# A change to a kernel

A Trainium2 kernel in raw Bass. Each change is traced through the code before it is run; then its result is given, and at the end why.

## The inputs

From the reference program:

~~~python
D_MODEL = 1024
BATCH = 1
SEQ = 256
DEPTH = 2
PLE_DIM = 256
N_EVEN = (DEPTH + 1) // 2
N_ODD = DEPTH // 2
SSD_HEADS = 16
SSD_HEAD_DIM = 64
SSD_INNER = SSD_HEADS * SSD_HEAD_DIM
SSD_GROUPS = 2
SSD_HPG = SSD_HEADS // SSD_GROUPS
SSD_STATE = 128
SSD_CONV = 4
SSD_CHUNK = 128
SSD_XBC = SSD_INNER + 2 * SSD_GROUPS * SSD_STATE
SC_DIM = 1024
SC_CONV = 3
MIX_IN = SSD_INNER + SSD_XBC + SSD_HEADS + 3 * SC_DIM
MIX_OUT = SSD_INNER + SC_DIM
ATTN_HEADS = 16
ATTN_KV_HEADS = 4
ATTN_GROUP = ATTN_HEADS // ATTN_KV_HEADS
ATTN_HEAD_DIM = 64
WINDOW = 128
ATTN_BLOCK = 128
QKV_DIM = (ATTN_HEADS + 2 * ATTN_KV_HEADS) * ATTN_HEAD_DIM
D_FF = ((8 * D_MODEL + 3 * 256 - 1) // (3 * 256)) * 256
ALPHA = (2 * DEPTH) ** 0.25
BETA = (8 * DEPTH) ** -0.25
LN_EPS = 1e-5
RMS_EPS = 1e-5
DEPTH_2 = 1
CHUNK = 64
D_MIX = D_MODEL
HEAD_DIM = 64
D_RWKV = D_MIX // 2
D_SB = D_MIX - D_RWKV
H_RWKV = D_RWKV // HEAD_DIM
H_SB = D_SB // HEAD_DIM
DECAY_LORA = 64
ICLR_LORA = 64
VRES_LORA = 32
def setup_inputs(seed=0):
    out = dict(first_inputs(seed))
    for name, value in second_inputs(seed + 1).items():
        if name != "x":
            out[name + "_2"] = value
    for name, value in third_inputs(seed + 2).items():
        if name != "x":
            out[name + "_3"] = value
    return out
def setup_inputs(seed=0):
    import zlib
    import numpy as np
    out = dict(_drawn_inputs(seed))
    spreads = {}
    factors = {'ssd_conv_b': 6.449,
     'ssd_d': 3.119,
     'ssd_norm_w': 8.0,
     'b_qkv': 5.614,
     'attn_sinks': 8.0,
     'b_o': 3.273,
     'b_ple_gate': 6.59,
     'norm1_g_2': 5.566,
     'norm2_g_2': 18.833,
     'decay_up_2': 4.528,
     'iclr_a0_2': 7.187,
     'k_k_2': 53.048,
     'k_a_2': 3.154,
     'lnx_w_2': 64.0,
     'lnx_b_2': 64.0,
     'q_norm_g_2': 33.081,
     'k_norm_g_2': 45.304,
     'sb_out_g_2': 54.048,
     'router_b_2': 53.896,
     'exp_b1_2': 41.088,
     'exp_b2_2': 64.0,
     'b_ada_3': 4.96,
     'g_pre_3': 3.423,
     'g_post_3': 37.76,
     'g_q_lat_3': 24.439,
     'g_kv_lat_3': 16.622,
     'b_merge_3': 64.0}
    for name, (base, spread) in spreads.items():
        noise = np.random.default_rng([zlib.crc32(name.encode()), seed]).standard_normal(out[name].shape)
        drawn = base * np.exp(spread * noise) if base else spread * noise
        out[name] = jnp.asarray(drawn.astype(out[name].dtype))
    for name, factor in factors.items():
        out[name] = (out[name] * factor).astype(out[name].dtype)
    return out
~~~

## The kernel

This version passes the check below. Parts that the changes do not touch are left out, as marked.

~~~python
import numpy as np
from contextlib import ExitStack
import concourse.bass as bass
from concourse import mybir
F32 = mybir.dt.float32
I32 = mybir.dt.int32
BF16 = mybir.dt.bfloat16
U32 = mybir.dt.uint32
ALU = mybir.AluOpType
ACT = mybir.ActivationFunctionType
AX = mybir.AxisListType.X
P = 128
TOK = 256
NB = TOK // P
D = 1024
DT = D // P
# ... lines 17 to 54 left out
    at, out = 0, {}
# ... lines 56 to 110 left out
        self.sem, self.base, self.raised = sem, 0, 0
    def at(self, n):
        return self.base + n
# ... lines 114 to 118 left out
    def close(self, n):
        self.base += n
class Core:
# ... lines 122 to 129 left out
        self.ps = ctx.enter_context(nc.psum_tensor("ps", [P, 8, 512], F32))
# ... lines 131 to 142 left out
        self.rstd, self.gain = self.sb("norm_rstd", [P, TOK]), self.sb("norm_gain", [P, DT])
        small = self.sb("modulations", [P, 48 + 24])
        self.mod2, self.mod3 = small[:, 0:48], small[:, 48:72]
        self.stream, self.issued, self.used = panels_in_turn(STREAM_1), 0, 0
# ... lines 147 to 152 left out
        at, n = self.v_at[name]
        return self.vec[0:parts, at + i:at + i + 1]
    def vs(self, name):
        at, n = self.v_at[name]
        return self.vec[:, at:at + n]
    def m(self, name, i=0, w=None):
        at, n = self.m_at[name]
# ... lines 160 to 165 left out
    def link(self, which, eng):
        sig = self.chain[which]
        def link(ins):
            sig.base += 1
            ins.then_inc(sig.sem, 1)
            eng.wait_ge(sig.sem, sig.base)
        return link
# ... lines 173 to 188 left out
class NormTail:
    def __init__(self, core, out, src, gain, shift):
        self.core, self.out, self.src, self.gain, self.shift_of = core, out, src, gain, shift
        self.scaled, self.ready = core.sem_g, core.sem_h
# ... lines 193 to 202 left out
    def shift(self, act):
# ... lines 204 to 206 left out
    def wait(self, pe, k):
        pe.wait_ge(self.ready.sem, self.ready.at(k + 1))
    def close(self):
        self.scaled.close(DT)
        self.ready.close(DT)
# ... lines 212 to 237 left out
def linear(core, name, src, tiles, head=None, act_work=None, pool_work=None, source=None, sync_work=None, weave=None, banks=4, seven=None):
# ... lines 239 to 270 left out
    def wait_tile(eng, i):
        which, n = order[i]
        eng.wait_ge(evac[which].sem, evac[which].at(n))
    core.wait_tile = wait_tile
# ... lines 275 to 282 left out
    with core.block() as block:
# ... lines 284 to 338 left out
        def evacuations(eng, which):
            link = core.link(which, eng)
            woven = weave.on(which, eng)
            for i, (e, take, after) in enumerate(tiles):
# ... lines 343 to 361 left out
                if e == which:
                    if fast[q]:
                        f = fast_panels.index(last_panel[q])
                        eng.wait_ge(seven.combined.sem, seven.combined.at(f + 1))
                        part = seven.tile(f, c)
                    else:
# ... lines 368 to 371 left out
                        part = core.ps[:, bank_of[n, c], 0:TOK]
                    take(eng, part).then_inc(evac[which].sem, 1)
                    if after is not None:
                        after(eng, link, wait_tile)
# ... lines 376 to 406 left out
    core.used = mine[-1] + 1
# ... lines 408 to 414 left out
class SevenProducts:
# ... lines 416 to 421 left out
    def __init__(self, core, s, parts, signals):
        def sb(name, shape):
            return s.enter_context(core.nc.sbuf_tensor("seven_" + name, shape, F32))
        self.core, self.names, self.groups = core, tuple(parts), {}
        self.first_pair, self.moving_of, self.keepers = {}, {}, {}
        for name, (first, moving, keeper, groups) in parts.items():
            self.first_pair[name], self.moving_of[name], self.keepers[name] = first, moving, keeper
            for k0, n in groups.items():
                self.groups[name, k0] = n
        self.weights = sb("weights", [P, self.BUFFERS, 3, KG // 2, P])
# ... lines 432 to 437 stand in the diff
        return self.stage[:, n % 2, c * TOK:c * TOK + TOK]
    def wait(self, pe, product, f, name, j, k0):
        if product in self.SUMMED:
            pe.wait_ge(self.summed.sem, self.summed.at(4 * f + self.SUMMED[product]))
        if product in self.TURNED and j == self.first_pair[name]:
            pe.wait_ge(self.turned.sem, self.turned.at(4 * self.groups[name, k0] + self.TURNED[product]))
# ... lines 444 to 447 left out
        at = tile[0] * PANEL + tile[1] * P
# ... lines 449 to 451 left out
            return self.moving_of[name](product, k0, p)
        k, b = {1: (p, 0), 2: (half + p, 0), 3: (half + p, 1)}[product]
        return source(k0 + k)[:, b * P:b * P + P]
# ... lines 455 to 460 stand in the diff
        w = core.ring[:, slot, 0:kn * PANEL].rearrange("p (h k c n) -> p h k c n", h=2, c=2, n=P)
        a11, a12, a21, a22 = w[:, 0, :, 0, :], w[:, 1, :, 0, :], w[:, 0, :, 1, :], w[:, 1, :, 1, :]
        s1, s2, s4 = (self.weights[:, f % self.BUFFERS, n, 0:kn // 2, :] for n in range(3))
        pool.tensor_tensor(s1, a21, a22, ALU.add).then_inc(summed.sem, 1)
        pool.tensor_tensor(a21, a11, a21, ALU.subtract).then_inc(summed.sem, 1)
        pool.wait_ge(summed.sem, summed.at(4 * f + 1))
        pool.tensor_tensor(s2, s1, a11, ALU.subtract).then_inc(summed.sem, 1)
        pool.wait_ge(summed.sem, summed.at(4 * f + 3))
        pool.tensor_tensor(s4, a12, s2, ALU.subtract).then_inc(summed.sem, 1)
# ... lines 470 to 478 left out
    def copy_first(self, act, n, one):
        if n >= 1:
            act.wait_ge(self.combined.sem, self.combined.at(n))
        act.activation(self.part[:, 0:P], one, ACT.Copy).then_inc(self.copied.sem, 1)
    def combine_first(self, dve, link, n, one):
        part = self.part
# ... lines 485 to 489 left out
    def combine_rest(self, dve, n, two):
        dve.tensor_tensor(self.stage[:, n % 2, 0:3 * P], self.part[:, :], two[:, 0:3 * P], ALU.add).then_inc(self.combined.sem, 1)
# ... lines 492 to 495 left out
    def close(self, panels):
        self.summed.close(4 * panels)
        self.turned.close(4 * len(self.groups))
        self.copied.close(panels)
        self.combined.close(panels)
# ... lines 501 to 509 left out
def bcast(ap, shape):
    return ap.to_broadcast(shape)
def copy_tiles(core, dst, eng="act", func=None, bias=None, scale=1.0):
# ... lines 513 to 519 left out
class Loaded:
    def __init__(self, sig):
        self.sig = sig
    def wait(self, pe, k):
        if k == 0:
            pe.wait_ge(self.sig.sem, self.sig.at(16))
# ... lines 526 to 529 left out
    def shift(self, act):
# ... lines 531 to 535 left out
    def close(self):
        pass
class RmsNorm(NormTail):
    def __init__(self, core, out, g, scale, shift):
# ... lines 540 to 542 left out
        self.squared, self.var, self.rooted, self.summed, self.inverse = core.sem_a, core.sem_b, core.sem_c, core.sem_d, core.sem_e
    def sums(self, pe):
        core = self.core
        for k in range(DT):
            pe.wait_ge(self.squared.sem, self.squared.at(k + 1))
            mm = pe.matmul(core.ps[:, 4, 0:TOK], core.m("ones"), self.out[:, k, :], start=(k == 0), stop=(k == DT - 1))
        mm.then_inc(self.summed.sem, 1)
    def squares(self, act):
        core = self.core
        core.load_table(act, ACT.Sqrt)
        for k in range(DT):
            act.activation(self.out[:, k, :], core.x[:, k, :], ACT.Square).then_inc(self.squared.sem, 1)
        act.wait_ge(self.var.sem, self.var.at(1))
        act.activation(core.rstd[:, :], core.rstd[:, :], ACT.Sqrt).then_inc(self.rooted.sem, 1)
    def root(self, dve):
        core = self.core
        dve.scalar_tensor_tensor(out=core.gain[:, :], in0=self.one_less, scalar=1.0, in1=self.g, op0=ALU.add, op1=ALU.mult)
        dve.wait_ge(self.summed.sem, self.summed.at(1))
# ... lines 561 to 564 left out
    def close(self):
        super().close()
        self.squared.close(DT)
        for sig in (self.var, self.rooted, self.summed, self.inverse):
            sig.close(1)
def ssd_layer(core, run, s):
    nc, ps = core.nc, core.ps
# ... lines 572 to 584 left out
    xd, sq, rstd = xbc, z, seg
    (dt_done, decay_done, dte_ready, conv_done, silu_done, small_turned, cols_copied, x_turned, x_taken, btok_ready, xde_ready,
     cbm_ready, state_summed, state_ready, bc_ready, seg_ready, exp_ready, w_ready, y_ready, y_taken, gated, squared,
     squares_summed, var_ready, root_ready, scaled) = core.shared[:26]
# ... lines 589 to 592 left out
    def conv(link, dve, dst, src, w, n, bias=None):
# ... lines 594 to 612 left out
    for t in range(DT):
# ... lines 614 to 616 left out
        def after(e, link, wait_tile, t=t):
# ... lines 618 to 646 left out
        link = core.link("act", act)
# ... lines 648 to 668 left out
        link(dve.scalar_tensor_tensor(out=dt[:, :], in0=dt[:, :], scalar=0.0, in1=ab[:, :], op0=ALU.max, op1=ALU.add))
        link(dve.tensor_scalar(ab[:, :], dt[:, :], acc[:, 0:1], -1.0, ALU.mult, ALU.mult))
        for c in range(NB):
            link(dve.tensor_tensor_scan(acs[:, c * P:c * P + P], core.m("ones")[0:16, :],
                                        ab[:, c * P:c * P + P], 0.0, ALU.mult, ALU.add))
# ... lines 674 to 751 left out
        for part in range(3):
# ... lines 753 to 786 left out
    def vector(dve):
        link = core.link("dve", dve)
# ... lines 789 to 803 left out
        dve.tensor_tensor(cbm[:, :, :], ps[:, 5, :].rearrange("p (a b) -> p a b", b=P),
                          bcast(core.m("tri_le").unsqueeze(1), [P, 4, P]), ALU.mult).then_inc(cbm_ready.sem, 1)
# ... lines 806 to 857 left out
        for t in range(DT):
            dve.wait_ge(gated.sem, gated.at(t + 1))
            dve.scalar_tensor_tensor(out=xd[:, t, :], in0=xd[:, t, :], scalar=core.v("ssd_norm", t),
                                     in1=rstd[:, t // 4, :], op0=ALU.mult, op1=ALU.mult).then_inc(scaled.sem, 1)
# ... lines 862 to 876 left out
    def xd_ready(pe, k):
        pe.wait_ge(scaled.sem, scaled.at(k + 1))
    def close():
        for sig, n in ((acs_split, 1), (x_loaded, 16), (dtw_loaded, 16), (vec_loaded, 16), (mat_loaded, 16), (core.sem_e, 1)):
            sig.close(n)
        for sig, n in zip(core.shared, (1, 1, 1, XBC_T, 3, 1, 1, NB, NB, 1, 1, 1, 1, 1, *(SSD_HEADS,) * 5, DT, DT, DT, 1, 1, 1, DT, 1, 1)):
            sig.close(n)
# ... lines 884 to 886 left out
class LayerNorm:
    def __init__(self, core, run, n, g, b, first, alpha, split, fill):
        self.core, self.run, self.n, self.first, self.alpha, self.fill = core, run, n, first, alpha, fill
        self.g, self.b = g, b
        names = ("csummed", "centered", "squared", "mean", "power", "offset", "var", "rooted", "inverse", "moved", "scaled", "ready",
# ... lines 892 to 902 stand in the diff
        self.wait(pe, "ready", k + 1)
    def tile(self, m):
        def take(e, p):
            x = self.core.x[:, m, :]
            if m < 6 and self.alpha != 1.0 and not self.split:
                return e.scalar_tensor_tensor(out=x, in0=x, scalar=self.alpha, in1=p, op0=ALU.mult, op1=ALU.add)
            return e.tensor_tensor(x, x, p, ALU.add)
        return ("dve", take, None)
    def keep(self, dve, j, k0, part):
        x = self.core.x[:, 2 * j:2 * j + 2, :]
        if k0 == 0 and j < 3:
            return dve.scalar_tensor_tensor(out=x, in0=x, scalar=self.alpha, in1=part, op0=ALU.mult, op1=ALU.add)
        return dve.tensor_tensor(x, x, part, ALU.add)
    def tensor(self, pe):
        core, ps, x, sq, ones = self.core, self.core.ps, self.core.x, self.run.sq, self.core.m("ones")
        yield self.first + 5
# ... lines 919 to 924 stand in the diff
        pe.matmul(ps[:, 5, 0:TOK], ones, self.run.shift[:, :], start=True, stop=False)
        self.wait(pe, "squared", 3)
        pe.matmul(ps[:, 5, 0:TOK], ones, sq[:, 6, :], start=False, stop=False)
        self.fill(pe, 1)
        core.wait_tile(pe, self.first + 7)
        pe.matmul(ps[:, 4, TOK:], ones, x[:, 7, :], start=False, stop=True).then_inc(*self.inc("mean"))
        self.wait(pe, "squared", 4)
        pe.matmul(ps[:, 5, 0:TOK], ones, sq[:, 7, :], start=False, stop=True).then_inc(*self.inc("power"))
        self.fill(pe, 4)
    def scalar(self, act):
        core, x, sq = self.core, self.core.x, self.run.sq
        yield self.first + 5
        core.load_table(act, ACT.Sqrt)
        for i in range(2):
            self.wait(act, "centered", i + 1)
            act.activation(sq[:, 3 * i:3 * i + 3, :], x[:, 3 * i:3 * i + 3, :], ACT.Square).then_inc(*self.inc("squared"))
        for t in (6, 7):
            yield self.first + t
            core.wait_tile(act, self.first + t)
            act.activation(sq[:, t, :], x[:, t, :], ACT.Square).then_inc(*self.inc("squared"))
        self.wait(act, "var", 1)
        act.activation(core.rstd[:, :], core.rstd[:, :], ACT.Sqrt, bias=self.run.eps[:, :]).then_inc(*self.inc("rooted"))
# ... lines 947 to 982 stand in the diff
                                      op1=ALU.mult))
        self.wait(dve, "power", 1)
        dve.scalar_tensor_tensor(out=rstd[:, :], in0=ps[:, 5, 0:TOK], scalar=1.0 / D, in1=run.shift[:, :], op0=ALU.mult,
                                 op1=ALU.add).then_inc(*self.inc("var"))
        link(dve.tensor_tensor(x[:, 0:4, :], x[:, 0:4, :], across(run.offset, 4), ALU.add))
        self.wait(dve, "rooted", 1)
        dve.reciprocal(rstd[:, :], rstd[:, :]).then_inc(*self.inc("inverse"))
        self.wait(dve, "inverse", 1)
        for k in range(DT):
            if k == 4:
                self.wait(dve, "moved", 1)
            dve.scalar_tensor_tensor(out=x[:, k, :], in0=x[:, k, :], scalar=self.g(k), in1=rstd[:, :], op0=ALU.mult,
                                     op1=ALU.mult).then_inc(*self.inc("scaled"))
    def gpsimd(self, pool):
        x = self.core.x
        yield self.first + 7
        self.wait(pool, "squared", 4)
        self.wait(pool, "offset", 1)
        pool.tensor_tensor(x[:, 4:8, :], x[:, 4:8, :], bcast(self.run.offset[:, :].unsqueeze(1), [P, 4, TOK]),
                           ALU.add).then_inc(*self.inc("moved"))
class LeadingNorm:
    def __init__(self, core, run, first):
        self.core, self.run, self.first = core, run, first
        self.squared, self.var, self.rooted, self.summed, self.inverse = core.sem_a, core.sem_b, core.sem_c, core.sem_d, core.sem_e
    def tensor(self, pe):
        core = self.core
        for m in range(DT):
            yield min(self.first + m + 1, self.first + DT - 1)
            pe.wait_ge(self.squared.sem, self.squared.at(m + 1))
            mm = pe.matmul(core.ps[:, 4, 0:TOK], core.m("ones"), self.run.sq[:, m, :], start=(m == 0), stop=(m == DT - 1))
        mm.then_inc(self.summed.sem, 1)
    def scalar(self, act):
        yield self.first - 1
        self.core.load_table(act, ACT.Sqrt)
        for m in range(DT):
            yield self.first + m
            act.wait_ge(self.run.x_added.sem, self.run.x_added.at(DT + m + 1))
            act.activation(self.run.sq[:, m, :], self.core.x[:, m, :], ACT.Square).then_inc(self.squared.sem, 1)
        act.wait_ge(self.var.sem, self.var.at(1))
        act.activation(self.core.rstd[:, :], self.core.rstd[:, :], ACT.Sqrt).then_inc(self.rooted.sem, 1)
    def vector(self, dve):
        core = self.core
        yield self.first - 1
        dve.scalar_tensor_tensor(out=core.gain[:, :], in0=core.mod2[:, 8:16], scalar=1.0, in1=core.vs("norm1"), op0=ALU.add, op1=ALU.mult)
        yield self.first + DT - 1
        dve.wait_ge(self.summed.sem, self.summed.at(1))
        dve.tensor_scalar(core.rstd[:, :], core.ps[:, 4, 0:TOK], 1.0 / D, RMS_EPS, ALU.mult, ALU.add).then_inc(self.var.sem, 1)
        dve.wait_ge(self.rooted.sem, self.rooted.at(1))
        dve.reciprocal(core.rstd[:, :], core.rstd[:, :]).then_inc(self.inverse.sem, 1)
    def close(self):
        self.squared.close(DT)
        for sig in (self.var, self.rooted, self.summed, self.inverse):
            sig.close(1)
ADA_BANK = 3
class Modulations:
    def __init__(self, core, run):
        self.core, self.run = core, run
# ... lines 1040 to 1042 left out
        core = self.core
        i, w = next_panel(core, pe)
        name, j = core.stream[i][0:2]
        which = 0 if name == "ada2" else 1
# ... lines 1047 to 1054 left out
    def fill(self, pe, n):
        for _ in range(n):
            self.step(pe)
    def finish(self, n, name, out, bias, slot):
        core, ps, rows = self.core, self.core.ps, self.run.rows
        half = out.shape[-1] // 2
        def vector(dve):
            yield slot
            dve.wait_ge(core.panel_used.sem, core.panel_used.at(self.last[name] + 1))
            dve.tensor_copy(rows[:, :], ps[:, ADA_BANK, 0:PANEL]).then_inc(self.rows_ready.sem, 1)
            yield slot + 2
            dve.wait_ge(self.folded.sem, self.folded.at(n + 1))
            for c in range(2):
                dve.tensor_tensor(out[:, c::2], ps[:, ADA_BANK, PANEL + c * 32:PANEL + c * 32 + half], bias[:, c::2], ALU.add)
# ... lines 1069 to 1076 left out
class PairedAttention:
# ... lines 1078 to 1080 left out
        self.core, self.prob, self.pt, self.st, self.mask = core, prob, pt, st, mask
        names = ("scored", "largest", "shifted", "exped", "summed_up", "inverted", "normed", "turned", "copied", "weighed", "stored")
        self.sem = dict(zip(names, signals))
    def wait(self, eng, name, n):
        eng.wait_ge(self.sem[name].sem, self.sem[name].at(n))
    def inc(self, name):
        return self.sem[name].sem, 1
    def close(self, pairs):
        for name, sig in self.sem.items():
            sig.close(2 * pairs if name in ("scored", "largest") else pairs)
    def scores(self, pe, p):
        ps, S, W = self.core.ps, self.SCORE_AT, self.W
# ... lines 1093 to 1105 left out
        ps, ident = self.core.ps, self.core.m("ident")
# ... lines 1107 to 1115 left out
        ps, pt, T, W = self.core.ps, self.pt, self.TURN_AT, self.W
# ... lines 1117 to 1124 left out
    def shift(self, dve, p):
# ... lines 1126 to 1143 left out
    def normalise(self, dve, p):
# ... lines 1145 to 1151 left out
        for b, (lo, hi) in enumerate(self.SPANS):
            part = pr[:, :, lo:hi]
# ... lines 1154 to 1175 left out
class WindowAttention(PairedAttention):
    def __init__(self, core, run):
        super().__init__(core, core.shared[42:53], run.prob, run.att_pt, run.st, "band")
        self.run = run
# ... lines 1180 to 1201 left out
    def tensor(self, pe):
        ps, fill = self.core.ps, self.run.modulations.fill
# ... lines 1204 to 1238 left out
    def vector(self, dve):
        core = self.core
        yield QKV0 + 5
        self.shift(dve, 0)
        yield QKV0 + 6
        self.shift(dve, 1)
        self.normalise(dve, 0)
        for p in range(8):
            yield min(QKV0 + 8 + p, QKV0 + 11)
            if p >= 1:
                self.store(dve, p - 1)
            if p + 2 < 8:
                self.shift(dve, p + 2)
            if p == 3:
                dve.wait_ge(core.panel_used.sem, core.panel_used.at(self.run.last_qkv + 1))
            if p >= 3:
                for m in {3: (0, 1), 4: (2, 3), 5: (4, 5), 6: (6, 7)}.get(p, ()):
                    dve.tensor_scalar(core.x[:, m, :], core.x[:, m, :], ALPHA, core.v("b_o", m), ALU.mult,
                                      ALU.add).then_inc(self.run.residual_ready.sem, 1)
            if p + 1 < 8:
                self.normalise(dve, p + 1)
        self.store(dve, 7)
        dve.wait_ge(self.run.residual_ready.sem, self.run.residual_ready.at(DT))
# ... lines 1262 to 1264 left out
        self.core, self.bias = core, bias
# ... lines 1266 to 1283 left out
    def vector(self, dve):
        E, bias, rest = N_EXPERTS, self.bias, self.rest
        yield UP0 + 10
        dve.wait_ge(self.cast.sem, self.cast.at(1))
        dve.tensor_tensor(rest[:, :], rest[:, :], bias[:, :], ALU.subtract).then_inc(self.left.sem, 1)
        yield UP0 + 18
        dve.wait_ge(self.cast.sem, self.cast.at(2))
        dve.tensor_tensor(rest[2 * E:, :], rest[2 * E:, :], bias[2 * E:, :], ALU.subtract).then_inc(self.left.sem, 1)
    def close(self):
        for sig, n in ((self.loaded, 16 * BIAS_PARTS), (self.cast, 2), (self.left, 2)):
            sig.close(n)
# ... lines 1295 to 1303 left out
        at, total = offsets(sizes)
# ... lines 1305 to 1326 left out
        self.sq, self.shift, self.offset = sb("ln_sq", [P, DT, TOK]), sb("ln_shift", [P, TOK]), sb("ln_offset", [P, TOK])
        self.eps, self.rows = sb("ln_eps", [P, 1]), sb("ada_rows", [P, PANEL])
        self.p_in = sb("ple_in", [P, DEPTH, 2, TOK])
        core.cond = sb("cond", [P, 2, DT, 63])
# ... lines 1331 to 1336 left out
        def gate(e, ps, j=j):
            return e.activation(h[:, j, :], ps, ACT.Silu)
        def up(e, ps, j=j):
# ... lines 1340 to 1343 left out
def embedding_tiles(core, run, layer, first):
# ... lines 1345 to 1347 left out
    for m in range(DT):
        def take(e, ps, m=m):
            core.wait_tile(e, first + m)
            return e.tensor_tensor(gate[:, m, :], gate[:, m, :], ps, ALU.mult)
        def after(e, link, wait_tile, m=m):
            wait_tile(e, first + DT + m)
            e.tensor_tensor(x[:, m, :], x[:, m, :], gate[:, m, :], ALU.add).then_inc(run.x_added.sem, 1)
        tiles.append(("dve", take, after))
    return tiles
def first_block(core, bias):
    nc = core.nc
    with ExitStack() as s:
        run = FirstRun(core, s)
        parts_of_bias = BiasParts(core, s, bias)
        run.modulations = mods = Modulations(core, run)
        ssd_tiles, ssd, (y_sc, xd), xd_ready, loads, ssd_close = ssd_layer(core, run, s)
        norms = [LayerNorm(core, run, n, (lambda k, l=l, g=g: core.v(g, l * DT + k)), (lambda k, l=l, b=b: core.v(b, l * DT + k)), first,
                           alpha, split, mods.fill)
# ... lines 1366 to 1371 stand in the diff
            return ("act", lambda e, p: e.activation(run.qkv[:, m, :], p, ACT.Identity, bias=core.v("b_qkv", m)), None)
        def attended(m):
            which, add, _ = norms[2].tile(m)
            def take(e, p):
# ... lines 1376 to 1378 left out
        tiles = ssd_tiles + [norms[0].tile(m) for m in range(DT)]
        tiles += ffn_tiles(core, run, UP0) + [norms[1].tile(m) for m in range(DT)] + embedding_tiles(core, run, 0, PG0)
        tiles += [qkv_tile(m) for m in qkv_bias] + [attended(m) for m in range(DT)]
        tiles += ffn_tiles(core, run, UP1) + [norms[3].tile(m) for m in range(DT)] + embedding_tiles(core, run, 1, PG1)
# ... lines 1383 to 1416 left out
                return run.ffn_h[:, k0 + p, P:TOK]
            return h_turned[:, {5: 0, 6: 1, 4: 2}[product], k0 // 2 + p, :]
        parts_fast = {}
        for n, name in enumerate(("ffn_up0", "ffn_dn0", "ffn_up1", "ffn_dn1")):
# ... lines 1421 to 1426 stand in the diff
                norm.wait(dve, "ready", DT)
                seven.turn(dve, 4 * layer, core.x[:, 0:4, :], core.x[:, 4:8, :], *(x_turned[:, i, :, :] for i in (0, 2, 1, 3)))
            return program
        def turn_h(layer, first):
# ... lines 1431 to 1443 left out
        linear(core, parts, None, tiles, head=head, act_work=more_loads, pool_work=clear, banks=3,
               source=Loaded(core.sem_f), seven=seven,
               weave=Weave((*pe_ssd, *(n.tensor for n in norms), window.tensor, modulation_rest, *(f[0] for f in finishes), leading.tensor),
                           (*act_ssd, *(n.scalar for n in norms), parts_of_bias.scalar, window.scalar, leading.scalar),
                           (*dve_ssd, *(n.vector for n in norms), *turns, parts_of_bias.vector, window.vector, *(f[1] for f in finishes), leading.vector),
                           (*pool_ssd, *(n.gpsimd for n in norms))))
        ssd_close()
# ... lines 1451 to 1457 stand in the diff
            sig.close(n)
class Mixer2:
    def __init__(self, core, s, y):
        nc = core.nc
# ... lines 1462 to 1466 left out
        at, total = offsets(sizes)
        arena = s.enter_context(nc.sbuf_tensor("mix2_arena", [P, total], F32))
        def view(name, pattern=None, first=0, length=None, **dims):
            lo = at[name][0] + first
            part = arena[:, lo:lo + (length or at[name][1] - first)]
# ... lines 1472 to 1484 left out
        self.mm = view("mm", "p (n i j t) -> p n i j t", i=2, j=2, t=C)
# ... lines 1486 to 1493 left out
        self.y_sq = view("mm", first=0, length=1024, **tiles)
# ... lines 1495 to 1497 left out
        self.sq = y
# ... lines 1499 to 1504 left out
def rwkv_programs(core, b2):
    ps = core.ps
# ... lines 1507 to 1522 left out
    sem = {n: reused[i] if i < len(reused) else core.counter("rwkv_" + n) for i, n in enumerate(names)}
    b2.rwkv_signals, b2.y_done = sem.values(), sem["y_done"]
    b2.rounds_copied = sem["copied"]
    def wait(eng, name, n):
        eng.wait_ge(sem[name].sem, sem[name].at(n))
    def inc(name):
        return sem[name].up()
# ... lines 1530 to 1540 left out
    def tensor(pe):
# ... lines 1542 to 1675 left out
        def each(b):
# ... lines 1677 to 1843 left out
    def vector(dve):
        link = core.link("dve", dve)
        both = core.m("lt64", 0, 2 * C)
        def shift(t):
# ... lines 1848 to 1859 left out
            dve.tensor_tensor(en[:, t, :], kk[:, t, :], kk[:, t, :], ALU.mult).then_inc(*inc("squared"))
# ... lines 1861 to 2018 left out
def stick_programs(core, b2):
    ps, ident = core.ps, core.m("ident")
    H, W, T4 = 8, 3 * P, 4
    q, k, v = (b2.qkv[:, 4 * i:4 * i + 4, :] for i in range(3))
    sq, lg, ln, vt, comp = b2.sq, b2.lg, b2.ln, b2.stick_vt, b2.qk_comp
# ... lines 2024 to 2030 left out
    sem = dict(zip(names, core.shared))
    b2.qk_var, opened = core.shared[len(names):len(names) + 2]
    def wait(eng, name, n):
        eng.wait_ge(sem[name].sem, sem[name].at(n))
    def inc(name):
        return sem[name].sem, 1
# ... lines 2037 to 2143 left out
        link = core.link("dve", dve)
# ... lines 2145 to 2201 left out
def mixers(core, y, scale1, shift1, halves):
    with ExitStack() as s:
        b2 = Mixer2(core, s, y)
        rwkv, stick = rwkv_programs(core, b2), stick_programs(core, b2)
        norm = NormTail(core, b2.h, core.x, lambda k: core.gain[:, k:k + 1], lambda k: shift1[:, k:k + 1])
# ... lines 2207 to 2214 left out
        for sig in b2.rwkv_signals:
            sig.settle()
        for sig, n in zip(core.shared, (2, 1, 1, 1, 1, 2, 2, 2, 8, 8, 8, 8, 8, 8, 8, 8, 8, 8, 8, 4, 1, 1, 1, 1, 1, 1, 1, 8)):
# ... lines 2218 to 2221 left out
        self.core, self.y = core, y
# ... lines 2223 to 2241 left out
        core, x = self.core, self.core.x
# ... lines 2243 to 2279 left out
        self.core, self.sq = core, sq
        self.squared, self.var, self.rooted, self.summed, self.inverse, self.kept = (
            core.sem_a, core.sem_b, core.sem_c, core.sem_d, core.sem_e, core.sem_f)
    def weights(self, dve):
        core = self.core
# ... lines 2285 to 2290 left out
        core = self.core
# ... lines 2292 to 2298 left out
        core = self.core
# ... lines 2300 to 2304 left out
        core = self.core
# ... lines 2306 to 2309 left out
    def close(self):
        self.squared.close(DT)
        self.kept.close(DT)
        for sig in (self.var, self.rooted, self.summed, self.inverse):
            sig.close(1)
class LoopChain:
    def __init__(self, sig, eng, u, per_turn):
        self.sig, self.eng, self.u, self.per_turn, self.n = sig, eng, u, per_turn, 0
# ... lines 2318 to 2323 left out
def mixture_of_experts(core, h, norm, bias, ring, rw):
    nc, ps = core.nc, core.ps
    E, S = N_EXPERTS, UNIT
    X = UNITS - E
    ident = core.m("ident")
    with ExitStack() as s:
# ... lines 2330 to 2392 left out
        def add(dve, u):
            for n, (q, i) in enumerate(((0, 0), (0, 1), (1, 0), (1, 1))):
                part = acc[:, 4 * i + 2 * q:4 * i + 2 * q + 2, :]
# ... lines 2396 to 2520 left out
                    link(dve.tensor_tensor_scan(cum[:, :], core.m("ones")[:, 0:E], more[:, :], 0.0, ALU.mult, ALU.add))
# ... lines 2522 to 2555 left out
        with core.block() as block:
# ... lines 2557 to 2587 left out
            def _(pe):
                n = pair_count(pe)
                with pe.Fori(0, n) as v:
                    for odd in range(2):
                        u = v * 2 + odd
                        def panel(j):
                            if j % 2 == 0:
                                sig = ring.loaded_at(j // 2, odd)
# ... lines 2596 to 2653 left out
            def _(dve):
# ... lines 2655 to 2680 left out
                for i, (q, half) in enumerate(((0, 0), (0, 1), (1, 0), (1, 1))):
                    first = 4 * half + 2 * q
                    part = acc[:, first:first + 2, :]
# ... lines 2684 to 2694 left out
        self.core = core
# ... lines 2696 to 2713 left out
        core = self.core
# ... lines 2715 to 2722 left out
def moe_layer(core, h, bias, ring, rw):
    mod = core.mod2
    norm = RmsNorm(core, h, core.vs("norm2"), mod[:, 32:40], mod[:, 24:32])
# ... lines 2726 to 2731 left out
    core.stream, core.issued, core.used = panels_in_turn(stream), 0, 0
    core.turn = 0
# ... lines 2734 to 2752 left out
        self.part = sb("part", [P, 2, TOK])
# ... lines 2754 to 2761 left out
def projections(core, b3):
    ps, ident = core.ps, core.m("ident")
    lat, z, mb, q, kv, merge, part, vt = b3.lat, b3.z, b3.mb, b3.q, b3.kv, b3.merge, b3.part, b3.vt
    names = ("squared", "lat_summed", "lat_var", "lat_root", "lat_inverse", "lat_scaled", "angles_done", "sines_done", "swapped", "taken",
             "roped", "keyed", "v_turned", "v_copied", "biases_ready")
    sem = dict(zip(names, core.shared))
    b3.sem = sem
    def wait(eng, name, n):
        eng.wait_ge(sem[name].sem, sem[name].at(n))
    def inc(name):
        return sem[name].sem, 1
# ... lines 2773 to 2835 left out
    def vector(dve):
        link = core.link("dve", dve)
        gate = core.mod3[:, 16:24]
        dve.tensor_scalar(b3.half_bias[:, :], core.vs("b_merge"), 0.5, None, ALU.mult)
        dve.scalar_tensor_tensor(out=b3.gg[:, :], in0=gate, scalar=0.5, in1=core.vs("g_post"), op0=ALU.mult,
                                 op1=ALU.mult).then_inc(*inc("biases_ready"))
        dve.wait_ge(core.const_loaded.sem, core.const_loaded.at(16))
        link(dve.tensor_copy(b3.pos[:, :], b3.pos_int[:, :]))
        rope_angles(dve, link, core, b3)
        dve.sem_inc(*inc("angles_done"))
        yield 5
        wait(dve, "lat_summed", 1)
        rs = b3.lat_rs
        for i, width in enumerate((2 * P, P)):
            ins = dve.tensor_scalar(rs[:, i * TOK:i * TOK + TOK], ps[:, 4, i * TOK:i * TOK + TOK], 1.0 / width, RMS_EPS, ALU.mult, ALU.add)
        ins.then_inc(*inc("lat_var"))
        yield 6
        wait(dve, "lat_root", 1)
        dve.reciprocal(rs[:, :], rs[:, :]).then_inc(*inc("lat_inverse"))
        wait(dve, "lat_inverse", 1)
        for k in range(3):
            g, i = (core.v("g_q_lat", k), 0) if k < 2 else (core.v("g_kv_lat"), 1)
            dve.scalar_tensor_tensor(out=lat[:, k, :], in0=lat[:, k, :], scalar=g, in1=rs[:, i * TOK:i * TOK + TOK], op0=ALU.mult,
                                     op1=ALU.mult).then_inc(*inc("lat_scaled"))
        for i, t in enumerate(tiles):
            yield rope_slot[i]
            if i == 0:
                wait(dve, "sines_done", 1)
            sin, cos = sine(i)
            wait(dve, "swapped", i + 1)
            dve.tensor_tensor(part[:, i % 2, :], ps[:, bank(i), 0:TOK], sin, ALU.mult).then_inc(*inc("taken"))
            link(dve.tensor_tensor(t, t, cos, ALU.mult))
            wait(dve, "taken", i + 1)
            dve.tensor_tensor(t, t, part[:, i % 2, :], ALU.add).then_inc(*inc("roped"))
# ... lines 2870 to 2875 left out
    def close():
        for name, n in zip(names, (1, 1, 1, 1, 1, 3, 1, 1, MLA_ROPES + MB_ROPES, MLA_ROPES + MB_ROPES, MLA_ROPES + MB_ROPES, DT, 4, 4, 1)):
            sem[name].close(n)
# ... lines 2879 to 2891 left out
def paired_attention(core, b3):
    ps, ident = core.ps, core.m("ident")
# ... lines 2894 to 2896 left out
    sem = dict(zip(names, core.shared[15:]))
# ... lines 2898 to 2902 left out
    def wait(eng, name, n):
        eng.wait_ge(sem[name].sem, sem[name].at(n))
    def inc(name):
        return sem[name].sem, 1
# ... lines 2907 to 2955 left out
    def vector(dve):
        def shift(p):
            pr, t = prob[:, p % 2], st[:, p % 2]
            wait(dve, "scored", 2 * p + 2)
            if p >= 2:
                wait(dve, "turned", p - 1)
            dve.scalar_tensor_tensor(out=pr, in0=ps[:, SCORE_AT:SCORE_AT + 2, 0:W], scalar=96 ** -0.5 if p < MLA else HD ** -0.5,
                                     in1=bcast(core.m("causal", 0, W).unsqueeze(1), [P, 2, W]), op0=ALU.mult,
                                     op1=ALU.add).then_inc(largest.sem, 1)
            largest.base += 1
            dve.wait_ge(largest.sem, largest.base)
            for b, (lo, hi) in enumerate(spans):
                x = dve.tensor_reduce(t[:, 0, 2 * b:2 * b + 2], pr[:, :, lo:hi], AX, ALU.max)
            x.then_inc(largest.sem, 1)
            largest.base += 1
            dve.wait_ge(largest.sem, largest.base)
            dve.tensor_scalar(t[:, 1, :], t[:, 0, :], -1.0, None, ALU.mult).then_inc(*inc("shifted"))
        def normalise(p):
            pr, t = prob[:, p % 2], st[:, p % 2]
            wait(dve, "exped", p + 1)
            dve.reciprocal(t[:, 3, :], t[:, 2, :]).then_inc(*inc("inverted"))
            wait(dve, "inverted", p + 1)
            lo, hi = spans[1]
            for e in range(2):
                x = dve.tensor_scalar(pr[:, e, lo:hi], pr[:, e, lo:hi], t[:, 3, 2 + e:3 + e], None, ALU.mult)
            x.then_inc(*inc("normed_late"))
        def store(p):
            wait(dve, "summed", p + 1)
            o, z = (t[:, p, :].rearrange("p (b n) -> p b n", n=P) for t in (b3.o, b3.z))
            dve.tensor_tensor(o, ps[:, TURN_AT:TURN_AT + 2, W:W + P], z, ALU.mult).then_inc(*inc("stored"))
        steps = sorted([(SCORE[p], 1, p, shift) for p in range(PAIRS)] + [(SCORE[p], 2, p, normalise) for p in range(PAIRS)] + [
            (WEIGH[p], 0, p, store) for p in range(PAIRS)], key=lambda x: x[:2])
        for slot, _, p, step in steps:
            yield slot
            step(p)
# ... lines 2991 to 3016 left out
    def close():
        for name in names:
            sem[name].close(2 * PAIRS if name == "scored" else PAIRS)
    b3.stored = sem["stored"]
    return tensor, scalar, vector, close
def last_norm(core, b3, first):
    ps, x = core.ps, core.x
    out, sq, rs = b3.out, b3.out_sq, core.rstd
    squared, var, root, summed, inverse, added = core.sem_a, core.sem_b, core.sem_c, core.sem_d, core.sem_e, core.sem_f
# ... lines 3026 to 3041 left out
    def vector(dve):
        yield first + DT - 1
        dve.wait_ge(summed.sem, summed.at(1))
        dve.tensor_scalar(rs[:, :], ps[:, 4, 0:TOK], 1.0 / D, RMS_EPS, ALU.mult, ALU.add).then_inc(var.sem, 1)
        dve.wait_ge(root.sem, root.at(1))
        dve.reciprocal(rs[:, :], rs[:, :]).then_inc(inverse.sem, 1)
        dve.wait_ge(inverse.sem, inverse.at(1))
        link = core.link("dve", dve)
        for half in range(2):
            part = slice(4 * half, 4 * half + 4)
            link(dve.tensor_tensor(out[:, part, :], out[:, part, :], bcast(rs[:, :].unsqueeze(1), [P, 4, TOK]), ALU.mult))
            dve.tensor_tensor(x[:, part, :], x[:, part, :], out[:, part, :], ALU.add).then_inc(added.sem, 1)
    return tensor, scalar, vector
def third_block(core):
    nc, x = core.nc, core.x
    with ExitStack() as s:
        b3 = Block3(core, s)
        lat, z, mb, q, kv, merge, o, y, out, h = b3.lat, b3.z, b3.mb, b3.q, b3.kv, b3.merge, b3.o, b3.y, b3.out, b3.h
        shift = core.mod3[:, 0:8]
        norm = NormTail(core, h, x, lambda k: core.gain[:, k:k + 1], lambda k: shift[:, k:k + 1])
# ... lines 3062 to 3070 left out
        def moba_out(m):
# ... lines 3072 to 3074 left out
            def after(e, link, wait_tile):
# ... lines 3076 to 3090 left out
        pe_work, act_work, dve_work, pool_work, close = projections(core, b3)
        def wait(eng, name, n):
            eng.wait_ge(b3.sem[name].sem, b3.sem[name].at(n))
        b3.wait = wait
# ... lines 3095 to 3111 left out
        linear(core, sources, None, tiles, source=norm, act_work=positions, banks=3,
               weave=Weave((*pe_work, pe_att, outputs, pe_last), (act_work, act_att, merge_biases, act_last),
                           (dve_work, dve_att, dve_last), (pool_work,)))
        close()
        close_att()
        for sig, n in ((core.sem_a, DT), (core.sem_b, 1), (core.sem_c, 1), (core.sem_d, 1), (core.sem_e, 1), (core.sem_f, 2), (y_ready, DT)):
# ... lines 3118 to 3227 left out
~~~

## The check

Each version is built for the chip and then run in the instruction-level simulator with its race detector on. The run must end, and the outputs must be finite and agree with the reference within bounds. A version can fail by a data race, a semaphore race, a deadlock, NaN or inf, wrong values, a read of memory that it has not written, or a refusal by the build. The simulator fills memory that was never written with NaN and refuses most reads of bytes that still belong to an earlier tile.

## Change 1, to the kernel above

~~~diff
--- before.py
+++ after.py
@@ -432,6 +432,7 @@
         self.stage, self.part = sb("stage", [P, 2, 2 * TOK]), sb("part", [P, 3 * P])
         self.second = sb("second", [P, P])
         self.summed, self.turned, self.copied, self.combined = signals
+        self.quiet = {}
     def takes(self, name, j):
         return name in self.first_pair and j >= self.first_pair[name]
     def tile(self, n, c):
@@ -455,6 +456,8 @@
     def sums(self, pool, f, i, fast_panels):
         core, summed = self.core, self.summed
         slot, kn = i % RING, core.stream[i][3]
+        if core.stream[i][0:2] in self.quiet:
+            self.quiet[core.stream[i][0:2]](pool)
         pool.wait_ge(core.panel_loaded[slot].sem, core.panel_loaded[slot].at(16 * (i // RING + 1)))
         if f >= self.BUFFERS:
             pool.wait_ge(core.panel_used.sem, core.panel_used.at(fast_panels[f - self.BUFFERS] + 1))
@@ -892,11 +895,13 @@
                  "x_added_up", "squares_added_up")
         self.sem = dict(zip(names, (*core.shared[28:40], *core.shared[61:63])))
         self.split = split
+        self.added_before = 0
         self.each = dict(csummed=1, centered=2, squared=4, mean=1, power=1, offset=1, var=1, rooted=1, inverse=1, moved=1, scaled=DT, ready=DT, x_added_up=2,
                          squares_added_up=1)
     def wait(self, eng, name, i):
         sig = self.sem[name]
-        eng.wait_ge(sig.sem, sig.at(self.n * self.each[name] + i))
+        before = self.added_before if name == "x_added_up" else self.n * self.each[name]
+        eng.wait_ge(sig.sem, sig.at(before + i))
     def inc(self, name):
         return self.sem[name].sem, 1
     def hook(self, pe, k):
@@ -919,6 +924,21 @@
         self.wait(pe, "x_added_up", 1)
         pe.matmul(ps[:, 4, 0:TOK], ones, self.run.offset[:, :], start=True, stop=True).then_inc(*self.inc("csummed"))
         yield self.first + 7
+        if self.split:
+            self.wait(pe, "centered", 2)
+            for t in range(4, 8):
+                if t >= 6:
+                    core.wait_tile(pe, self.first + t)
+                mm = pe.matmul(ps[:, 4, TOK:], ones, x[:, t, :], start=(t == 4), stop=(t == 7))
+            mm.then_inc(*self.inc("mean"))
+            self.wait(pe, "squares_added_up", 1)
+            pe.matmul(ps[:, 5, 0:TOK], ones, self.run.shift[:, :], start=True, stop=False)
+            for t in (6, 7):
+                self.wait(pe, "squared", t - 3)
+                mm = pe.matmul(ps[:, 5, 0:TOK], ones, sq[:, t, :], start=False, stop=(t == 7))
+            mm.then_inc(*self.inc("power"))
+            self.fill(pe, 5)
+            return
         self.wait(pe, "x_added_up", 2)
         pe.matmul(ps[:, 4, TOK:], ones, self.run.offset[:, :], start=True, stop=False)
         self.wait(pe, "squares_added_up", 1)
@@ -947,36 +967,47 @@
         for k in range(DT):
             self.wait(act, "scaled", k + 1)
             act.activation(x[:, k, :], x[:, k, :], ACT.Identity, bias=self.b(k)).then_inc(*self.inc("ready"))
-    def vector(self, dve):
-        core, ps, x, run, rstd = self.core, self.core.ps, self.core.x, self.run, self.core.rstd
-        link = core.link("dve", dve)
-        def across(t, n):
-            return bcast(t[:, :].unsqueeze(1), [P, n, TOK])
-        for t in range(1, 5):
-            yield self.first + t
-            core.wait_tile(dve, self.first + t)
-            add = dve.tensor_tensor(run.offset[:, :], x[:, 0, :] if t == 1 else run.offset[:, :], x[:, t, :], ALU.add)
-            if t < 4:
-                link(add)
-        add.then_inc(*self.inc("x_added_up"))
-        yield self.first + 5
-        core.wait_tile(dve, self.first + 5)
-        self.wait(dve, "csummed", 1)
-        link(dve.tensor_scalar(run.shift[:, :], ps[:, 4, 0:TOK], -1.0 / (5 * P), None, ALU.mult))
-        for i in range(2):
-            part = x[:, 3 * i:3 * i + 3, :]
-            dve.tensor_tensor(part, part, across(run.shift, 3), ALU.add).then_inc(*self.inc("centered"))
-        late = x[:, 6:8, :]
-        link(dve.scalar_tensor_tensor(out=late, in0=late, scalar=self.alpha, in1=across(run.shift, 2), op0=ALU.mult, op1=ALU.add))
-        yield self.first + 6
+    def add_last(self, dve):
+        core, x, run = self.core, self.core.x, self.run
         core.wait_tile(dve, self.first + 6)
         self.wait(dve, "centered", 2)
         dve.tensor_tensor(run.offset[:, :], x[:, 5, :], x[:, 6, :], ALU.add).then_inc(*self.inc("x_added_up"))
         self.wait(dve, "squared", 2)
         dve.tensor_reduce(run.shift[:, :], run.sq[:, 0:6, :].rearrange("p t n -> p n t"), AX,
                           ALU.add).then_inc(*self.inc("squares_added_up"))
+    def vector(self, dve):
+        core, ps, x, run, rstd = self.core, self.core.ps, self.core.x, self.run, self.core.rstd
+        link = core.link("dve", dve)
+        def across(t, n):
+            return bcast(t[:, :].unsqueeze(1), [P, n, TOK])
+        summed = 4 if self.split else 5
+        for t in range(1, summed):
+            yield self.first + t
+            core.wait_tile(dve, self.first + t)
+            add = dve.tensor_tensor(run.offset[:, :], x[:, 0, :] if t == 1 else run.offset[:, :], x[:, t, :], ALU.add)
+            if t < summed - 1:
+                link(add)
+        add.then_inc(*self.inc("x_added_up"))
+        yield self.first + 5
+        core.wait_tile(dve, self.first + 5)
+        self.wait(dve, "csummed", 1)
+        link(dve.tensor_scalar(run.shift[:, :], ps[:, 4, 0:TOK], -1.0 / (summed * P), None, ALU.mult))
+        for i in range(2):
+            part = x[:, 3 * i:3 * i + 3, :]
+            dve.tensor_tensor(part, part, across(run.shift, 3), ALU.add).then_inc(*self.inc("centered"))
+        late = x[:, 6:8, :]
+        link(dve.scalar_tensor_tensor(out=late, in0=late, scalar=self.alpha, in1=across(run.shift, 2), op0=ALU.mult, op1=ALU.add))
+        if self.split:
+            self.wait(dve, "squared", 2)
+            dve.tensor_reduce(run.shift[:, :], run.sq[:, 0:6, :].rearrange("p t n -> p n t"), AX,
+                              ALU.add).then_inc(*self.inc("squares_added_up"))
+        yield self.first + 6
+        if not self.split:
+            self.add_last(dve)
         yield self.first + 7
         self.wait(dve, "mean", 1)
+        if self.split:
+            self.wait(dve, "squares_added_up", 1)
         dve.tensor_scalar(run.offset[:, :], ps[:, 4, TOK:], -1.0 / D, None, ALU.mult).then_inc(*self.inc("offset"))
         self.wait(dve, "offset", 1)
         link(dve.scalar_tensor_tensor(out=run.shift[:, :], in0=run.offset[:, :], scalar=-1.0, in1=run.offset[:, :], op0=ALU.mult,
@@ -1366,6 +1397,8 @@
                  for n, (g, b, l, first, alpha, split) in enumerate((
                      ("ln_mix_g", "ln_mix_b", 0, WOUT0, ALPHA, False), ("ln_ffn_g", "ln_ffn_b", 0, DN0, ALPHA, True),
                      ("ln_mix_g", "ln_mix_b", 1, WO0, 1.0, False), ("ln_ffn_g", "ln_ffn_b", 1, DN1, ALPHA, True)))]
+        for before, after in zip(norms, norms[1:]):
+            after.added_before = before.added_before + (1 if before.split else 2)
         window = WindowAttention(core, run)
         qkv_bias = [8, 9, 10, 11, 0, 1, 2, 3, 4, 5, 6, 7]
         def qkv_tile(m):
@@ -1421,6 +1454,8 @@
             parts_fast[name] = (1, turned_x, None, {0: 4 * (n // 2)}) if n % 2 == 0 else (
                 0, turned_h, norms[n].keep, {k0: 4 * (n // 2) + 1 + k0 // KG for k0 in range(0, FF_T, KG)})
         seven = SevenProducts(core, s, parts_fast, [core.counter("seven_" + n) for n in ("summed", "turned", "copied", "combined")])
+        for name, norm in (("ffn_up0", norms[0]), ("ffn_up1", norms[2])):
+            seven.quiet[name, 1] = lambda pool, norm=norm: norm.wait(pool, "scaled", DT)
         def turn_x(layer, first, norm):
             def program(dve):
                 yield first - 1
@@ -1451,7 +1486,7 @@
         parts_of_bias.close()
         leading.close()
         for name, sig in norms[0].sem.items():
-            sig.close(4 * norms[0].each[name])
+            sig.close(norms[3].added_before + 1 if name == "x_added_up" else 4 * norms[0].each[name])
         window.close(8)
         for sig, n in ((mods.rows_ready, 2), (mods.folded, 2), (window.v_turned, 1), (window.v_copied, 1), (run.residual_ready, DT),
                        (run.x_added, 2 * DT), (run.p_loaded, 16)):
~~~

### Trace

1. The hunks in order.
- `SevenProducts.__init__` gains `self.quiet = {}`, a host dictionary.
- `sums` on Pool calls `self.quiet[(name, j)](pool)` before the panel's load wait.
- `LayerNorm` gains `added_before`, and `wait` uses it as the offset for `x_added_up`.
- `LayerNorm.tensor` gains a `split` branch after `yield self.first + 7`. It touches PSUM bank 4 upper half, bank 5 lower half, `x[:, 4:8]`, `run.shift`, `sq[:, 6:8]`, and signals `mean` and `power`.
- `LayerNorm.vector`: for split norms the first sum covers 4 tiles, the square reduction moves to slot `first + 5`, and the tile 5 plus 6 sum is dropped. `add_last` keeps the old path. A wait on `squares_added_up` is added after the wait on `mean`.
- `first_block` fills `added_before`, sets two `quiet` entries, and changes the close of `x_added_up`.

2. Counts of `x_added_up`. Norms 0 to 3 have split False, True, False, True. `added_before` becomes 0, 2, 3, 5. A non-split norm increments twice (`add.then_inc` and `add_last`), a split norm once. Norm 0 waits for 1 and 2, norm 1 for 3, norm 2 for 4 and 5, norm 3 for 6. Total increments are 2+1+2+1 = 6, and the close is 5+1 = 6. The counts agree. `squares_added_up` stays at one per norm, 4 in all.

3. Quiet hook. The key is `("ffn_up0", 1)` and the value waits on `scaled` at `n*8 + 8`, on Pool, for norms 0 and 2. The vector loop's tile 4 waits for `moved`, which Pool's own `gpsimd` program raises at slot `first + 7`. Could Pool wait on `scaled` before issuing `moved`? That depends on where the Pool queue places `sums`, in omitted lines 376-406. The printed text does not decide it, so no fault is charged here. The lambda binds `norm=norm`, so both entries hold their own norm.

4. Arithmetic of the split branch. For t = 1, 2, 3 the vector program forms x0+x1+x2+x3 in `run.offset`; the trip t = 3 is the last and is not linked (`t < summed - 1` is 3 < 3). The scale is `-1.0 / (4 * P)`, so tiles 0 to 3 sum to zero over tiles and partitions after centring. PE then sums t = 4, 5, 6, 7 with `start=(t == 4), stop=(t == 7)`, which gives the total of all eight. Power is the six reduced squares through `run.shift` plus `sq` 6 and 7, with `t - 3` giving waits of 3 and 4. The values are right if every read sees the intended bytes.

5. Reads of x by PE. Tiles 4 and 5 are guarded by `self.wait(pe, "centered", 2)`. Tiles 6 and 7 are guarded by `core.wait_tile(pe, self.first + t)`. Tile 4's evacuation is no longer waited for in the shortened loop, but `wait_tile(dve, first + 5)` precedes the centring and its count on the same signal covers tile 4. The bank 4 upper half starts after `centered` 2, and the vector read of `ps[:, 4, 0:TOK]` is linked before that, so the two do not meet in the bank.

6. Vector at slot `first + 5`. The new `self.wait(dve, "squared", 2)` needs the two ACT squares, and those need `centered` 1 and 2, which the same vector program has already issued. The reduction overwrites `run.shift`. Its readers so far are the two centring ops, which `squared` 2 covers, and the `late` op, which is linked. This write is ordered.

7. Fill count. The old path has `fill(pe, 1)` and `fill(pe, 4)` with no panel taken between them; the split path has `fill(pe, 5)` at the end. The panel sequence is the same.

8. The next access to `run.shift` after the reduction. Split PE order is:
 - matmuls of x 4 to 7, then `mm.then_inc(*self.inc("mean"))`;
 - `self.wait(pe, "squares_added_up", 1)`;
 - `pe.matmul(ps[:, 5, 0:TOK], ones, self.run.shift[:, :], start=True, stop=False)`, carrying no increment;
 - the two `sq` matmuls, then `power`.

 Vector order at slot `first + 7` is: wait `mean` 1, wait `squares_added_up` 1, write `run.offset` with `offset` incremented, wait `offset` 1, then `link(dve.scalar_tensor_tensor(out=run.shift[:, :], in0=run.offset[:, :], scalar=-1.0, ...` and only afterwards `self.wait(dve, "power", 1)`.

9. Question: what holds the vector write of `run.shift` until PE has read the square sums? The `mean` increment rides on the matmul of tile 7, which is issued before the shift matmul, so its arrival says nothing about that later read. The added wait on `squares_added_up` concerns vector's own reduction, already finished, not PE's consumption of it. The wait on `offset` is vector's own. The wait on `power`, which would cover the read, stands after the write. ACT and Pool give no cover either: vector waits on neither between `mean` and the write.

10. Comparison with the non-split order. There the shift matmul on `ps[:, 5]` is issued before the x7 matmul that carries `mean`, and the Trainium skill's PSUM page states that matmuls start and complete in program order. So `mean` used to imply that `run.shift` had been read. Moving the mean group ahead of it for split norms removed that cover.

11. With numbers for norm 1: `mean` reaches 2 on the x7 matmul. PE then has the shift matmul of 256 columns still to run; vector may start `offset` at once and then store minus the squared offset into `run.shift`. No semaphore separates the two, and the Trainium skill's overview says engines run in parallel and synchronise only through semaphores. The same pair recurs in norm 3. If the write came first, the mean of squares would be lost from the variance.

12. Other neighbours. `run.offset`: in split norms PE reads it only in the `csummed` matmul, and vector's later write comes after `csummed`, so it is closed. The bank 5 read by vector for `var` follows `power`, so it is closed too.

13. Weighing. The Pool hook rests on lines left out. The unordered read and write of `run.shift` lies wholly in printed lines, occurs in both split norms, and does not depend on timing for a detector that tracks ordering. On the expected timing PE may well read first, so the values could come out right, but the order is not enforced. The forecast is a data race between PE's read of `run.shift` and the vector write of minus the squared offset.

Verdict before the run: it fails with a data race (chance of passing: 6 in 100).

### Result

The version failed with a data race.

~~~text
RaceCondition: Single-core race (core 0)
WRITE(ln_shift) without proper synchronization with prior op READ(ln_shift) which is PE instruction #1553, but this WRITE is only synchronized with PE instructions through #1552.
Prior Instruction I-2386 :  PE Matmult wait:S[layer_signal62]>=2 out=[dt.float32@ps_set+2560:[[4096, 128], [1, 256]]] in=[dt.float32@ln_shift_set:[[256, 128], [1, 256]], dt.float32@mat_set+704:[[3414, 128], [1, 128]]] start_tensor_calc=True stop_tensor_calc=False tile_size=(128, 128) tile_position=(0, 0) 
Current Instruction I-6161 : DVE TensorScalarPtr wait:S[layer_signal33]>=2 out=[dt.float32@ln_shift_set:[[256, 128], [1, 256]]] in=[dt.float32@ln_offset_set:[[256, 128], [1, 256]], -1, dt.float32@ln_offset_set:[[256, 128], [1, 256]]] op0=AluOpType.mult reverse0=False op1=AluOpType.mult reverse1=False apply_transpose=False is_tensor_scalar_addr=False is_scalar_tensor_tensor=True is_tensor_tensor_scan=False negate_second_output=False  update:S[dve_chain]++1
~~~

## Trying a fix

Steps 8 to 11 found this fault. PE #1553 is the `run.shift` matmul after `squares_added_up` (`layer_signal62` >= 2); `mean` covers only #1552, the tile-7 matmul. I-6161, after `offset` (`layer_signal33` >= 2), is norm 1's vector overwrite. Split norms need `power` before it.

~~~diff
--- before.py
+++ after.py
@@ -1011,4 +1011,6 @@
         dve.tensor_scalar(run.offset[:, :], ps[:, 4, TOK:], -1.0 / D, None, ALU.mult).then_inc(*self.inc("offset"))
         self.wait(dve, "offset", 1)
+        if self.split:
+            self.wait(dve, "power", 1)
         link(dve.scalar_tensor_tensor(out=run.shift[:, :], in0=run.offset[:, :], scalar=-1.0, in1=run.offset[:, :], op0=ALU.mult,
                                       op1=ALU.mult))
~~~

In a split norm `power` rides on the last bank 5 matmul, so it implies that the earlier matmul has read `run.shift`. PE needs only squares, evacuations and `squares_added_up` to raise it, none of which waits for the delayed write, so no cycle appears. No count changes, and the later `power` wait stays harmless. The remaining risk is a hidden second fault, mainly from the Pool hook in norm 2, whose queue order is partly left out. Chance of passing: 88 in 100.

The patched version passed the check.

The patched version passed, though not on a chip. The run confirms that the fault is cured and no second one shows. The added `power` wait also holds the overwrite until the two `sq` matmuls after the read are done, in both split norms. The forecast's "PE needs only squares, evacuations and `squares_added_up`" is false: `self.wait(pe, "centered", 2)` stands there too, already raised by vector.

## Why change 1 failed

The rule that decides is that engines are ordered only through semaphores, from the Trainium skill's overview, and that an increment covers no matmul issued after the one that carries it. Before the change the shift matmul stood ahead of the x7 matmul, and the program order of matmuls made `mean` cover the read. A chip is exposed too: nothing holds the write back until PE has read `run.shift`. No run shown gives wrong values there.

The trace in hindsight. The forecast of the trace was right, by the real cause; steps 8 to 11 decided it. Recounts hold: `x_added_up` totals 6 and closes at 6, and `mean` reaches 2 in norm 1. Step 11 overstates an effect: an early write would lose the squares of tiles 0 to 5 held in `run.shift`, while tiles 6 and 7 still come through `sq`. Step 3 rested on left-out lines for where Pool takes its panels; the patched version keeps that hook, so its pass settles for the check that Pool does not deadlock there. Step 11's repeat in norm 3 follows from the same code, but the message names one pair. Step 7's fill count and step 2's closes are also kept by the patched version.

To carry over. When matmuls are reordered around the one that carries a semaphore increment, list every operand read and PSUM write that the increment used to cover. Check that each later overwrite of those operands, and each later access to those outputs by another engine, still waits, directly or through other waits, for an increment carried by that matmul, by a later one or by an explicit drain of PE behind it.
